# A change to a kernel

A Trainium2 kernel in Tile for eight cores. Each change is traced through the code before it is run; then its result is given, and at the end why.

## The inputs

From the reference program:

~~~python
D_MODEL = 1024
BATCH = 1
SEQ = 2048
DEPTH = 1
N_MIXERS = 4
N_HEADS = 16
HEAD_DIM = D_MODEL // N_HEADS
D_FF = ((8 * D_MODEL // 3 + 127) // 128) * 128
SHORT_CONV_K = 3
CONFORMER_K = 31
FFN_CONV_K = 3
FOX_Q_BLOCK = 128
MOBA_BLOCK = 256
MOBA_TOPK = 3
MOBA_Q_CHUNK = 64
ALIBI_MAX_EXP = 8.0
RMS_EPS = 1e-6
LN_EPS = 1e-5
NEG_INF = -1e30
kernel_name = 'hybrid_interleaved_conv_fox_moba_block'
_drawn_inputs = setup_float32
def setup_float32(seed: int = 0) -> dict:
    key = jax.random.key(0)
    ks = iter(jax.random.split(key, 40))
    f32 = jnp.float32
    D = D_MODEL
    def w(shape, fan_in, mult=1.0):
        return jax.random.normal(next(ks), shape, f32) * (mult * fan_in ** -0.5)
    def gain(shape):
        return 1.0 + 0.02 * jax.random.normal(next(ks), shape, f32)
    def bias(shape):
        return 0.02 * jax.random.normal(next(ks), shape, f32)
    n_a, n_b, n_c, n_d = [len(range(m, DEPTH, N_MIXERS)) for m in range(N_MIXERS)]
    return {
        'x': jax.random.normal(next(ks), (BATCH, SEQ, D), f32),
        'c': jax.random.normal(next(ks), (BATCH, D), f32),
        'ln_mix_g': gain((DEPTH, D)),
        'ln_ffn_g': gain((DEPTH, D)),
        'ada_w': w((DEPTH, D, 6 * D), D, 0.5),
        'ada_b': bias((DEPTH, 6 * D)),
        'ffn_up': w((DEPTH, D, 2 * D_FF), D),
        'ffn_conv': w((DEPTH, FFN_CONV_K, D_FF), FFN_CONV_K),
        'ffn_down': w((DEPTH, D_FF, D), D_FF),
        'sc_in': w((n_a, D, 3 * D), D),
        'sc_conv': w((n_a, SHORT_CONV_K, D), SHORT_CONV_K),
        'sc_out': w((n_a, D, D), D),
        'cf_in': w((n_b, D, 2 * D), D),
        'cf_dw': w((n_b, CONFORMER_K, D), CONFORMER_K),
        'cf_dw_b': bias((n_b, D)),
        'cf_ln_g': gain((n_b, D)),
        'cf_ln_b': bias((n_b, D)),
        'cf_out': w((n_b, D, D), D),
        'fox_in': w((n_c, D, 3 * D + N_HEADS), D),
        'fox_bf': jax.random.uniform(next(ks), (n_c, N_HEADS), f32, 1.0, 4.0),
        'fox_qn': gain((n_c, HEAD_DIM)),
        'fox_kn': gain((n_c, HEAD_DIM)),
        'fox_out': w((n_c, D, D), D),
        'moba_in': w((n_d, D, 3 * D), D),
        'moba_qn': gain((n_d, HEAD_DIM)),
        'moba_kn': gain((n_d, HEAD_DIM)),
        'moba_out': w((n_d, D, D), D),
    }
def setup_float32(seed=0):
    import zlib
    import numpy as np
    out = dict(_drawn_inputs(seed))
    spreads = {}
    factors = {'ln_mix_g': 4.511, 'ln_ffn_g': 39.138}
    for name, (base, spread) in spreads.items():
        noise = np.random.default_rng([zlib.crc32(name.encode()), seed]).standard_normal(out[name].shape)
        drawn = base * np.exp(spread * noise) if base else spread * noise
        out[name] = jnp.asarray(drawn.astype(out[name].dtype))
    for name, factor in factors.items():
        out[name] = (out[name] * factor).astype(out[name].dtype)
    return out
def setup_inputs():
    return {k: jnp.asarray(v).astype(jnp.bfloat16) for k, v in setup_float32(0).items()}
~~~

## The kernel

This version passes the check below.

~~~python
import concourse.bass as bass
import concourse.tile as tile
from concourse import mybir
from concourse.libnrt import PhysicalAddress
from concourse.masks import make_identity
from concourse.replica_groups import get_dma_mask_from_physical, logical_to_physical_core_id
BF = mybir.dt.bfloat16
F32 = mybir.dt.float32
ACT = mybir.ActivationFunctionType
ALU = mybir.AluOpType
D = 1024
DFF = 2816
NJ = DFF // 128
RMS_EPS = 1e-6
GROUPS = [list(range(8))]
PIECES = ((0, 0, 512), (0, 512, 512), (1, 0, 256), (1, 256, 256), (1, 512, 256), (1, 768, 128), (1, 896, 128))
def input_shard_spec():
    return {}
def kernel(tc, ins, outs):
    nc = tc.nc
    x = ins["x"][0]
    out = outs[0][0]
    with (
        tc.sbuf_pool(name="cst", bufs=1) as cst,
        tc.sbuf_pool(name="wk", bufs=1) as wk,
        tc.sbuf_pool(name="tmp", bufs=3) as tmp,
        tc.sbuf_pool(name="wpool", bufs=1) as wp,
        tc.psum_pool(name="psum", bufs=8) as pp,
        tc.manual_schedule(engines={mybir.EngineType.PE, mybir.EngineType.SP}),
    ):
        def psum(dt=F32):
            return pp.tile([128, 512 if dt == F32 else 1024], dt, name="ps", tag="ps")
        def after(load, inst):
            tc.add_manual_dep(
                load.ins, inst.ins.name,
                mybir.DependencyInfo(mybir.DependencyClass.Sync, mybir.DependencyReason.DATA),
                reason="order",
            )
        def to_all(cc, sem, dst, src):
            for arm in tc.SwitchCoreId([mybir.EngineType.Pool], n=128):
                rank = arm.logical % 8
                me = logical_to_physical_core_id(arm.logical)
                peers = [logical_to_physical_core_id(arm.logical - rank + r) for r in range(8)]
                masks = [get_dma_mask_from_physical(me, p) if p != me else 0xFFFF for p in peers]
                free, engines = set(range(16)), {}
                for p, m in sorted(zip(peers, masks), key=lambda pm: bin(pm[1]).count("1")):
                    pick = sorted(e for e in free if m >> e & 1)[:2]
                    free -= set(pick)
                    engines[p] = sum(1 << e for e in pick)
                send = []
                for p in peers:
                    to = PhysicalAddress.from_phys(p)
                    send.append(
                        bass.RemoteDMATransfer(
                            dma_engine_mask=engines[p], src=src,
                            dst=bass.Dst(dst(rank), rid=to.rid, pnc=to.pnc, write_sem=sem.sem),
                        )
                    )
                cc.remote_dma_fused(send)
        c_sb = cst.tile([128, 8], BF, name="c_sb")
        ada1 = cst.tile([128, 8, 256], BF, name="ada1")
        xin = [wk.tile([128, D], BF, name=f"x{t}", tag="e2k", bufs=4) for t in range(2)]
        xh = wk.tile([32, 128], BF, name="xh")
        rows = cst.tile([98, 128], BF, name="rows")
        b1 = cst.tile([2, 128], BF, name="b1")
        b2 = cst.tile([4, 128], BF, name="b2")
        lnm = cst.tile([8, 128], BF, name="lnm")
        ada_w = ins["ada_w"][0].rearrange("(p j) n -> p j n", j=8)
        sc_in = ins["sc_in"][0].rearrange("(k p) n -> p k n", p=128)
        off = {"b": 0, "c": D, "x": 2 * D}
        win = {}
        def load_in(typ, half, q=None, ks=(0, 8)):
            if (typ, half) not in win:
                win[typ, half] = wp.tile([128, 8, 512], BF, name="wbig", tag="wbig", bufs=6)
            o, n = (0, 512) if q is None else (q * 256, 256)
            c0 = off[typ] + half * 512 + o
            k0, k1 = ks
            return nc.sync.dma_start(
                out=win[typ, half][:, k0:k1, o : o + n], in_=sc_in[:, k0:k1, c0 : c0 + n]
            )
        for arm in tc.SwitchCoreId([mybir.EngineType.SP], n=128):
            rank = arm.logical % 8
            r0, c0 = rank * 256, rank * 256
            h0 = (r0 + 2044) % 2048
            nc.sync.dma_start(out=xin[1][:], in_=x[r0 + 128 : r0 + 256, :])
            nc.sync.dma_start(out=c_sb[:], in_=ins["c"][0].rearrange("(p j) -> p j", j=8))
            nc.sync.dma_start(out=xin[0][:], in_=x[r0 : r0 + 128, :])
            nc.sync.dma_start(out=xh[:], in_=x[h0 : h0 + 4, :].rearrange("t (k p) -> (t k) p", p=128))
            nc.sync.dma_start(out=ada1[:, 0:6], in_=ada_w[:, 0:6, c0 : c0 + 256])
            nc.sync.dma_start(out=b1[:], in_=ins["ada_b"][0][c0 : c0 + 256].rearrange("(r c) -> r c", c=128))
            nc.sync.dma_start(out=ada1[:, 6:8], in_=ada_w[:, 6:8, c0 : c0 + 256])
            nc.sync.dma_start(out=lnm[:], in_=ins["ln_mix_g"][0].rearrange("(k p) -> k p", p=128))
            load_in("c", 0, 0)
        pid = nc.vector.partition_id()
        m1 = cst.tile([128, 16], F32, name="m1")
        m2 = cst.tile([32, 128], BF, name="m2")
        xT = wk.tile([128, 8, 272], BF, name="xT")[:, :, 12:272]
        hT = wk.tile([128, 8, 272], BF, name="hT")[:, :, 12:272]
        with tc.collective(replica_groups=GROUPS, shared_outs=[m1[:], m2[:]], sems=2) as cc:
            with tc.manual_schedule(
                engines={mybir.EngineType.DVE, mybir.EngineType.Activation, mybir.EngineType.Pool}
            ):
                warm = cst.tile([128, 256], BF, name="warm")
                nc.vector.memset(warm[:], 0.0)
                ident = cst.tile([128, 128], BF, name="ident")
                make_identity(nc, ident[:])
                identf = cst.tile([128, 128], F32, name="identf")
                ones = cst.tile([128, 128], BF, name="ones")
                nc.vector.memset(ones[:], 1.0 / D)
                mhalf = cst.tile([128, 4], F32, name="mhalf")
                nc.vector.memset(mhalf[:], -0.5)
                maskt = cst.tile([128, 8], F32, name="maskt")
                nc.vector.memset(maskt[:], 1.0)
                nc.vector.memset(maskt[:, 0:1], 0.0)
                mask = cst.tile([128, 1], F32, name="mask")
                nc.vector.tensor_copy(identf[:], ident[:])
                nc.vector.tensor_copy(mask[:], maskt[:, bass.ds(pid, 1)])
                cs = cst.tile([128, 8], BF, name="cs")
                nc.scalar.activation(cs[:], warm[:, 0:8], ACT.Silu)
                ps_w, misc = psum(), psum()
                ps_n = [psum() for _ in range(4)]
                def squares(t, n):
                    junk = tmp.tile([128, 768], BF, name="junk", tag="f4")
                    junk2 = tmp.tile([128, 512], BF, name="junk2", tag="ta")
                    ma = wk.tile([128, 1], F32, name=f"ma{t}")
                    mb = wk.tile([128, 1], F32, name=f"mb{t}")
                    nc.scalar.activation(junk[:, 0:n], xin[t][:, 0:n], ACT.Square, scale=1.0 / 32.0, accum_out=ma[:])
                    nc.vector.scalar_tensor_tensor(
                        junk2[:, 0 : 1024 - n], xin[t][:, n:1024], 1.0 / D, xin[t][:, n:1024], ALU.mult, ALU.mult,
                        accum_out=mb[:],
                    )
                    return ma, mb
                def inv_rms(ma, mb, name):
                    ms = wk.tile([128, 1], F32, name=f"ms_{name}")
                    nc.vector.scalar_tensor_tensor(ms[:], ma[:], RMS_EPS, mb[:], ALU.add, ALU.add)
                    r = wk.tile([128, 1], F32, name=f"r_{name}")
                    nc.gpsimd.tensor_tensor(r[:], ms[:], mhalf[:, 0:1], ALU.pow)
                    return r
                def diag(r, eng=nc.vector):
                    n = r.shape[0]
                    dg = wk.tile([n, n], BF, name=f"dg_{r.name}")
                    made = eng.tensor_scalar(dg[:], ident[0:n, 0:n], r[:], None, ALU.mult)
                    return dg, made
                def raw(t, ps, ks=range(8)):
                    for k in ks:
                        nc.tensor.transpose(
                            ps[:, k * 128 : k * 128 + 128], xin[t][:, k * 128 : (k + 1) * 128], ident[:]
                        )
                def raw_out(t, ps):
                    nc.scalar.activation(
                        xT[:, :, 4 + t * 128 : 132 + t * 128], ps[:].rearrange("p (k t) -> p k t", k=8), ACT.Copy
                    )
                def normed_at(t, k):
                    if k == 0:
                        return ps_w[:, 256 + 128 * t : 384 + 128 * t]
                    at = 256 * (k % 4 // 2) + 128 * t
                    return ps_n[2 * (k // 4) + k % 2][:, at : at + 128]
                def normed(t, dg, ks=range(8)):
                    for k in ks:
                        nc.tensor.matmul(
                            normed_at(t, k),
                            lhsT=xin[t][:, k * 128 : (k + 1) * 128], rhs=dg[:], start=True, stop=True,
                        )
                def halo(c0, rhs):
                    nc.tensor.matmul(misc[:, c0 : c0 + 32], lhsT=xh[:], rhs=rhs, start=True, stop=True)
                    return misc[:, c0 : c0 + 32].rearrange("p (t k) -> p k t", k=8)
                four = wk.tile([32, 4], F32, name="four")
                nc.vector.tensor_reduce(
                    four[:], identf[0:32, 0:32].rearrange("p (t k) -> p t k", k=8), mybir.AxisListType.X, ALU.add
                )
                same = wk.tile([32, 32], F32, name="same")
                nc.vector.tensor_copy(
                    same[:].rearrange("p (t k) -> p t k", k=8), four[:].unsqueeze(2).to_broadcast([32, 4, 8])
                )
                ps_x = [psum(BF), psum(BF)]
                def matvec(js):
                    for h in range(2):
                        for j in js:
                            mv = nc.tensor.matmul(
                                ps_n[3][:, 32 * h : 32 * h + 32], lhsT=ada1[:, j, h * 128 : h * 128 + 128],
                                rhs=cs[:, j : j + 1].to_broadcast([128, 32]),
                                start=False, stop=j == 7, skip_group_check=True,
                            )
                    return mv
                raw(1, ps_x[1])
                sq1 = squares(1, 570)
                nc.scalar.activation(cs[:], c_sb[:], ACT.Silu)
                r1 = inv_rms(*sq1, "1")
                raw(0, ps_x[0], range(6))
                xhT = halo(0, ident[0:32, 0:32])
                sqh = wk.tile([32, 1], F32, name="sqh")
                junkh = wk.tile([32, 128], BF, name="junkh")
                nc.vector.scalar_tensor_tensor(junkh[:], xh[:], 1.0 / D, xh[:], ALU.mult, ALU.mult, accum_out=sqh[:])
                nc.tensor.matmul(ps_n[1][0:32, 0:1], lhsT=same[:], rhs=sqh[:], start=True, stop=True)
                r0 = inv_rms(*squares(0, 600), "0")
                msh = wk.tile([32, 1], F32, name="msh")
                nc.vector.tensor_scalar(msh[:], ps_n[1][0:32, 0:1], RMS_EPS, None, ALU.add)
                nc.scalar.activation(xT[:, :, 0:4], xhT, ACT.Copy)
                rh = wk.tile([32, 1], F32, name="rh")
                nc.gpsimd.tensor_tensor(rh[:], msh[:], mhalf[0:32, 0:1], ALU.pow)
                dg1, _ = diag(r1)
                nc.tensor.matmul(
                    ps_n[3][:, 0:64].rearrange("p (h n) -> p h n", h=2), lhsT=b1[:],
                    rhs=ident[0:2, 0:2].unsqueeze(2).to_broadcast([2, 2, 32]), start=True, stop=False, skip_group_check=True
                )
                m1_soon = matvec(range(6))
                matvec(range(6, 8))
                m1c = cst.tile([128, 2], F32, name="m1c")
                m1_ready = nc.vector.tensor_copy(m1c[:], ps_n[3][:, 0:64].rearrange("p (h n) -> p h n", h=2)[:, :, 0])
                to_all(cc, cc.sems[0], lambda r: m1[:, 2 * r : 2 * r + 2], m1c[:])
                cc.wait_inc(cc.sems[0], 16, acquire=[m1[:]])
                dg0, _ = diag(r0)
                nc.tensor.matmul(misc[:, 96:104], lhsT=lnm[:], rhs=ident[0:8, 0:8], start=True, stop=True)
                gm = cst.tile([128, 8], F32, name="gm")
                nc.vector.tensor_copy(gm[:], misc[:, 96:104])
                dgh, _ = diag(rh)
                normed(1, dg1, (0, 1, 3))
                normed(0, dg0, (0, 1, 3))
                normed(1, dg1, (2,))
                xnhp = halo(32, dgh[:])
                xnh = wk.tile([128, 8, 4], F32, name="xnh")
                nc.scalar.activation(xnh[:], xnhp, ACT.Copy, scale=mask[:])
                normed(1, dg1, (5, 7, 4, 6))
                normed(0, dg0, (2, 5, 7, 4, 6))
                gs1 = cst.tile([128, 8], F32, name="gs1")
                sh1 = m1
                nc.vector.scalar_tensor_tensor(gs1[:], m1[:, 8:16], 1.0, gm[:], ALU.add, ALU.mult)
                sh1m = wk.tile([128, 8], F32, name="sh1m")
                nc.vector.tensor_scalar(sh1m[:], sh1[:, 0:8], mask[:], None, ALU.mult)
                def modulated(k):
                    at = 256 * (k % 4 // 2)
                    src = ps_w[:, 256:512] if k == 0 else ps_n[2 * (k // 4) + k % 2][:, at : at + 256]
                    dst = hT[:, k, 4:260]
                    if k % 2 == 0:
                        nc.vector.tensor_scalar(dst, src, gs1[:, k : k + 1], sh1[:, k : k + 1], ALU.mult, ALU.add)
                    else:
                        nc.scalar.activation(
                            dst, src, ACT.Identity, bias=sh1[:, k : k + 1], scale=gs1[:, k : k + 1]
                        )
                hh = wk.tile([128, 8, 4], F32, name="hh")
                nc.gpsimd.tensor_tensor(hh[:], xnh[:], gs1[:].unsqueeze(2).to_broadcast([128, 8, 4]), ALU.mult)
                nc.gpsimd.tensor_tensor(
                    hT[:, :, 0:4], hh[:], sh1m[:].unsqueeze(2).to_broadcast([128, 8, 4]), ALU.add
                )
                for k in range(8):
                    modulated(k)
                raw_out(1, ps_x[1])
                ident_d = cst.tile([128, 128], BF, name="ident_d")
                nc.vector.tensor_scalar(ident_d[:], ident[:], float(D), None, ALU.mult)
            nc.sync.dma_start(out=rows[0:24], in_=ins["sc_conv"][0].rearrange("t (k p) -> (t k) p", p=128))
            nc.sync.dma_start(out=rows[24:32], in_=ins["ln_ffn_g"][0].rearrange("(k p) -> k p", p=128))
            nc.sync.dma_start(out=rows[32:98], in_=ins["ffn_conv"][0].rearrange("t (k p) -> (t k) p", p=128))
            after(load_in("x", 0, 0, (0, 4)), m1_soon)
            load_in("x", 0, 0, (4, 8))
            load_in("c", 0, 1)
            load_in("x", 0, 1)
            ada2 = wp.tile([128, 8, 512], BF, name="ada2", tag="L8", bufs=4, padded_shape=[128, 8, 528])
            for q in range(2):
                load_in("c", 1, q)
                for ks in ((0, 4), (4, 8)):
                    load_in("x", 1, q, ks)
            pid_sp = nc.sync.partition_id()
            nc.sync.dma_start(
                out=b2[:],
                in_=ins["ada_b"][0][bass.ds(pid_sp * 512 + 2048, 512)].rearrange("(r c) -> r c", c=128),
            )
            nc.sync.dma_start(
                out=ada2[:],
                in_=ada_w[:, :, bass.ds(pid_sp * 512 + 2048, 512)],
            )
            load_in("b", 0)
            for q in range(2):
                load_in("b", 1, q)
            up = ins["ffn_up"][0].rearrange("(k p) n -> p k n", p=128)
            down = ins["ffn_down"][0].rearrange("(k p) n -> p k n", p=128)
            wu = {}
            wd = []
            def load_ffn(qs):
                for q in qs:
                    for typ, o in (("u", 0), ("g", DFF)):
                        w = wp.tile([128, 8, 256], BF, name="wup", tag="wup", bufs=11)
                        nc.sync.dma_start(out=w[:], in_=up[:, :, o + q * 256 : o + q * 256 + 256])
                        wu[typ, q] = w
                    for i in {4: (0,), 5: (1,), 6: (2,), 9: (3,), 10: (4, 5)}.get(q, ()):
                        n = min(4, NJ - 4 * i)
                        w = wp.tile([128, 4, D], BF, name="wbig", tag="wbig", bufs=6)
                        nc.sync.dma_start(out=w[:, :n], in_=down[:, 4 * i : 4 * i + n, :])
                        wd.append(w)
            def mm_in(ps, typ, j, k, a=0, b=260):
                nc.tensor.matmul(
                    ps[:, 0 : b - a], lhsT=win[typ, j // 4][:, k, (j % 4) * 128 : (j % 4) * 128 + 128],
                    rhs=hT[:, k, a:b], start=k == 0, stop=k == 7,
                )
            cv = wp.tile([128, 8, 264], F32, name="cv", tag="L8", bufs=4)[:, :, 0:258]
            def conv_mix(j, pc, px):
                cx = tmp.tile([128, 260], BF, name="cx")
                nc.scalar.activation(cx[:], pc[:, 0:260], ACT.Copy)
                p = tmp.tile([128, 260], F32, name="p", tag="ta")
                nc.vector.tensor_tensor(p[:], px[:, 0:260], cx[:], ALU.mult)
                t1 = tmp.tile([128, 258], F32, name="t1", tag="tb")
                nc.scalar.activation(t1[:], p[:, 2:260], ACT.Copy, scale=cols[:, 16 + j : 17 + j])
                t2 = tmp.tile([128, 258], F32, name="t2", tag="tc")
                nc.vector.scalar_tensor_tensor(t2[:], p[:, 1:259], cols[:, 8 + j : 9 + j], t1[:], ALU.mult, ALU.add)
                nc.vector.scalar_tensor_tensor(cv[:, j, :], p[:, 0:258], cols[:, j : j + 1], t2[:], ALU.mult, ALU.add)
            cols = cst.tile([128, 98], F32, name="cols")
            grp = {("c", j): psum() for j in (0, 1)}
            def first_in(typ, ks):
                for k in ks:
                    for j in (0, 1):
                        mm_in(grp[typ, j], typ, j, k)
            first_in("c", (0, 1))
            raw(0, ps_x[0], range(6, 8))
            raw_out(0, ps_x[0])
            first_in("c", (2,))
            grp.update({("x", j): psum() for j in (0, 1)})
            first_in("x", (0, 1))
            for k in range(3, 8):
                first_in("c", (k,))
                first_in("x", (k - 1,))
            first_in("x", (7,))
            ps_r = psum()
            nc.tensor.matmul(ps_r[:, 0:98], lhsT=rows[:], rhs=ident[0:98, 0:98], start=True, stop=True)
            nc.vector.tensor_copy(cols[:], ps_r[:, 0:98])
            for j in (0, 1):
                conv_mix(j, grp["c", j], grp["x", j])
            for j in range(2, 8):
                pc, px = psum(), psum()
                for k in range(8):
                    mm_in(pc, "c", j, k)
                if j == 7:
                    ps_m2 = psum()
                    for b in range(4):
                        for i in range(8):
                            nc.tensor.matmul(
                                ps_m2[:, b : b + 1], lhsT=ada2[:, i, b * 128 : b * 128 + 128], rhs=cs[:, i : i + 1],
                                start=i == 0, stop=i == 7,
                            )
                    m2c = cst.tile([128, 4], BF, name="m2c")
                    nc.vector.tensor_copy(m2c[:], ps_m2[:, 0:4])
                for k in range(8):
                    mm_in(px, "x", j, k)
                conv_mix(j, pc, px)
                if j == 7:
                    ps_t2 = psum(BF)
                    nc.tensor.transpose(ps_t2[0:4, 0:128], m2c[:], ident[:])
                    m2s = cst.tile([4, 128], BF, name="m2s")
                    m2_ready = nc.vector.tensor_tensor(m2s[:], ps_t2[0:4, 0:128], b2[:], ALU.add)
                    to_all(cc, cc.sems[1], lambda r: m2[4 * r : 4 * r + 4, :], m2s[:])
                    cc.wait_inc(cc.sems[1], 16, acquire=[m2[:]])
                    wout = []
                    sc_out = ins["sc_out"][0].rearrange("(k p) n -> p k n", p=128)
                    for half in range(2):
                        w = wp.tile([128, 8, 512], BF, name=f"wout{half}", tag="L8", bufs=4)
                        for o in (0, 256):
                            c0 = half * 512 + o
                            ld = nc.sync.dma_start(out=w[:, :, o : o + 256], in_=sc_out[:, :, c0 : c0 + 256])
                            if c0 == 256:
                                after(ld, m2_ready)
                        wout.append(w)
                    load_ffn(range(8))
        gat = wk.tile([128, 8, 272], BF, name="gat")[:, :, 14:272]
        spans = ((0, 130), (130, 258))
        def b_block(h, j):
            a, b = spans[h]
            pb = psum()
            for k in range(8):
                mm_in(pb, "b", j, k, a + 2, b + 2)
            return nc.vector.tensor_tensor(gat[:, j, a:b], pb[:, 0 : b - a], cv[:, j, a:b], ALU.mult)
        for j in range(8):
            b_block(0, j)
        for j in range(2):
            b_block(1, j)
        ps_c2 = psum(BF)
        nc.tensor.transpose(ps_c2[:, 0:32], m2[:], ident[0:32, 0:32])
        mod2 = cst.tile([128, 32], F32, name="mod2")
        nc.vector.tensor_copy(mod2[:], ps_c2[:, 0:32])
        gs2 = cst.tile([128, 8], F32, name="gs2")
        nc.vector.scalar_tensor_tensor(gs2[:], mod2[:, 16:24], 1.0, cols[:, 24:32], ALU.add, ALU.mult)
        sh2 = mod2[:, 8:16]
        row2 = nc.dram_tensor("row2", [8, 128], BF)
        nc.gpsimd.dma_start(out=row2[:], in_=m2[24:32, :])
        gt1 = mod2[:, 0:8]
        x1T = wk.tile([128, 8, 272], BF, name="x1T")[:, :, 14:272]
        h2T = wk.tile([128, 8, 272], BF, name="h2T")[:, :, 14:272]
        sqs = [wk.tile([128, 8, 130], BF, name=f"sq{h}") for h in range(2)]
        part = [wk.tile([128, 2, 130], F32, name=f"part{h}") for h in range(2)]
        def out_proj(h, j):
            a, b = spans[h]
            py = psum()
            for k in range(8):
                nc.tensor.matmul(
                    py[:, 0 : b - a], lhsT=wout[j // 4][:, k, (j % 4) * 128 : (j % 4) * 128 + 128],
                    rhs=gat[:, k, a:b], start=k == 0, stop=k == 7,
                )
            nc.vector.scalar_tensor_tensor(
                x1T[:, j, a:b], py[:, 0 : b - a], gt1[:, j : j + 1], xT[:, j, 2 + a : 2 + b], ALU.mult, ALU.add
            )
            nc.scalar.activation(sqs[h][:, j, 0 : b - a], x1T[:, j, a:b], ACT.Square)
            n = b - a
            if j == 3:
                nc.gpsimd.tensor_tensor(
                    part[h][:, :, 0:n], sqs[h][:, 0:2, 0:n], sqs[h][:, 2:4, 0:n], ALU.add
                )
            if j == 5:
                nc.gpsimd.tensor_tensor(
                    sqs[h][:, 4:6, 0:n], part[h][:, :, 0:n], sqs[h][:, 4:6, 0:n], ALU.add
                )
        sh2m = cst.tile([128, 8], F32, name="sh2m")
        nc.vector.tensor_scalar(sh2m[:], sh2, mask[:], None, ALU.mult)
        def spread_diag(r, h):
            diag = wk.tile([128, 128], BF, name=f"diag{h}")
            (nc.gpsimd if h else nc.vector).tensor_scalar(diag[:], ident_d[:], r[:], None, ALU.mult)
            return diag
        def ssq(h):
            s0 = 2 if h == 0 else 0
            ps = psum()
            for j in range(4, 8):
                nc.tensor.matmul(ps[:, 0:1], lhsT=sqs[h][:, j, s0 : s0 + 128], rhs=ones[:, 0:1], start=j == 4, stop=j == 7)
            if h == 0:
                nc.tensor.matmul(ps[:, 8:16], lhsT=ones[:], rhs=sqs[0][:, 4:8, 0:2], start=True, stop=True)
            ms = wk.tile([128, 1], F32, name=f"n_ms{h}")
            r = wk.tile([128, 1], F32, name=f"n_r{h}")
            nc.vector.tensor_scalar(ms[:], ps[:, 0:1], RMS_EPS, None, ALU.add)
            nc.gpsimd.tensor_tensor(r[:], ms[:], mhalf[:, 0:1], ALU.pow)
            if h == 1:
                return r
            diag = spread_diag(r, 0)
            if h == 0:
                mb = wk.tile([128, 2], F32, name="n_mb")
                nc.vector.tensor_reduce(
                    mb[:], ps[:, 8:16].rearrange("p (k t) -> p t k", k=4), mybir.AxisListType.X, ALU.add
                )
                mbe = wk.tile([128, 2], F32, name="n_mbe")
                nc.vector.tensor_scalar(mbe[:], mb[:], RMS_EPS, None, ALU.add)
                rb = wk.tile([128, 2], F32, name="rb")
                nc.gpsimd.tensor_tensor(rb[:], mbe[:], mhalf[:, 0:2], ALU.pow)
            return diag, rb
        def spread(diag, h):
            ps = psum()
            nc.tensor.matmul(ps[:, 0:128], lhsT=ones[:], rhs=diag[:], start=True, stop=True)
            bs = wk.tile([128, 128], F32, name=f"bs{h}")
            nc.scalar.activation(bs[:], ps[:, 0:128], ACT.Copy)
            return ps, bs
        def before(r):
            u = wk.tile([128, 8, 2], F32, name="u")
            first = nc.vector.tensor_tensor(
                u[:], x1T[:, :, 0:2], r[:].unsqueeze(1).to_broadcast([128, 8, 2]), ALU.mult
            )
            after(first, last_gat)
            v = wk.tile([128, 8, 2], F32, name="v")
            nc.vector.scalar_tensor_tensor(
                v[:], u[:], mask[:], gs2[:].unsqueeze(2).to_broadcast([128, 8, 2]), ALU.mult, ALU.mult
            )
            nc.vector.tensor_tensor(
                h2T[:, :, 0:2], v[:], sh2m[:].unsqueeze(2).to_broadcast([128, 8, 2]), ALU.add
            )
        def modulate(h, k, bc):
            a, b = (2, 130) if h == 0 else spans[1]
            on_pool = k in ((5, 7) if h == 0 else (1, 3, 5, 7))
            t = tmp.tile([128, 128], F32, name="hp" if on_pool else "hn", bufs=3)
            if on_pool:
                nc.gpsimd.tensor_tensor(t[:], x1T[:, k, a:b], bc[1][:], ALU.mult)
                if h == 0:
                    nc.scalar.activation(
                        h2T[:, k, a:b], t[:], ACT.Identity, bias=sh2[:, k : k + 1], scale=gs2[:, k : k + 1]
                    )
                else:
                    nc.gpsimd.tensor_scalar(
                        h2T[:, k, a:b], t[:], gs2[:, k : k + 1], sh2[:, k : k + 1], ALU.mult, ALU.add
                    )
            else:
                nc.vector.scalar_tensor_tensor(
                    t[:], x1T[:, k, a:b], gs2[:, k : k + 1], bc[0][:, 0:128], ALU.mult, ALU.mult
                )
                nc.scalar.activation(h2T[:, k, a:b], t[:], ACT.Identity, bias=sh2[:, k : k + 1])
        res = wk.tile([128, 2, D], BF, name="res")
        def x1_nat(k):
            nc.sync.dma_start_transpose(out=res[:, :, k * 128 : k * 128 + 128], in_=x1T[:, k, 2:258])
        act = [wk.tile([128, 256], BF, name=f"act{j}") for j in range(NJ)]
        def mm_u(pu, j, k, a, n):
            q, o = j // 2, (j % 2) * 128
            nc.tensor.matmul(
                pu[:, 0 : n + 2], lhsT=wu["u", q][:, k, o : o + 128], rhs=h2T[:, k, a : a + n + 2],
                start=k == 0, stop=k == 7,
            )
        def mm_g(pg, j, k, a, n):
            q, o = j // 2, (j % 2) * 128
            nc.tensor.matmul(
                pg[:, 0:n], lhsT=wu["g", q][:, k, o : o + 128], rhs=h2T[:, k, a + 2 : a + n + 2],
                start=k == 0, stop=k == 7,
            )
        def glu(j, a, n, pu, pg):
            w = [cols[:, 32 + 22 * i + j : 33 + 22 * i + j] for i in range(3)]
            t1 = tmp.tile([128, 256], F32, name="f1", tag="ta")
            nc.scalar.activation(t1[:, :n], pu[:, 2 : n + 2], ACT.Copy, scale=w[2])
            t2 = tmp.tile([128, 256], F32, name="f2", tag="tb")
            nc.vector.scalar_tensor_tensor(t2[:, :n], pu[:, 1 : n + 1], w[1], t1[:, :n], ALU.mult, ALU.add)
            t3 = tmp.tile([128, 256], F32, name="f3", tag="tc")
            last = nc.vector.scalar_tensor_tensor(t3[:, :n], pu[:, 0:n], w[0], t2[:, :n], ALU.mult, ALU.add)
            s = tmp.tile([128, 256], F32, name="f4", tag="f4")
            nc.scalar.activation(s[:, :n], t3[:, :n], ACT.Silu)
            nc.vector.tensor_tensor(act[j][:, a : a + n], pg[:, 0:n], s[:, :n], ALU.mult)
            return last
        def ffn(j, a, n, aside=None):
            pu, pg = psum(), psum()
            for k in range(8):
                mm_u(pu, j, k, a, n)
            if aside:
                aside()
            for k in range(8):
                mm_g(pg, j, k, a, n)
            glu(j, a, n, pu, pg)
        def ffn_pair(j0, a, n, aside=None):
            ps = [(psum(), psum()) for _ in range(2)]
            for k in range(8):
                if aside and k == 6:
                    aside()
                for i in range(2):
                    mm_u(ps[i][0], j0 + i, k, a, n)
                    mm_g(ps[i][1], j0 + i, k, a, n)
            return [glu(j0 + i, a, n, *ps[i]) for i in range(2)]
        SPLIT = 8
        for j in range(8):
            out_proj(0, j)
        for j in range(2, 4):
            b_block(1, j)
        with tc.high_priority():
            diag_a, rb = ssq(0)
        for j in range(4, 8):
            last_gat = b_block(1, j)
        bc_a = spread(diag_a, 0)
        for j in range(8):
            out_proj(1, j)
            if j == 0:
                before(rb)
            modulate(0, j, bc_a)
        half_b = []
        def ssq_b():
            with tc.high_priority():
                half_b.append(ssq(1))
        for k in range(8):
            x1_nat(k)
        load_ffn(range(8, NJ // 2))
        gt2 = wk.tile([128, D], BF, name="gt2", tag="e2k", bufs=4)
        ld = nc.gpsimd.dma_start(out=gt2[:], in_=row2[:].rearrange("r c -> (r c)").unsqueeze(0).to_broadcast([128, D]))
        after(ld, last_gat)
        ffn_pair(0, 0, 128, ssq_b)
        ffn(2, 0, 128)
        bc_b = []
        diag_b = spread_diag(half_b[0], 1)
        def spread_b():
            with tc.high_priority():
                bc_b.extend(spread(diag_b, 1))
        for j in range(3, SPLIT):
            ffn(j, 0, 128)
            if j == 3:
                spread_b()
            for k in {3: (1, 3, 5, 7, 0, 2), 4: (4, 6)}.get(j, ()):
                modulate(1, k, bc_b)
        for j in range(2):
            ffn(j, 128, 128)
        for j in range(2, SPLIT):
            ffn(j, 128, 128)
        for j in range(SPLIT, NJ):
            ffn(j, 0, 256)
        land = [wp.tile([128, 7 * 512], BF, name=f"land{b}", tag="L8", bufs=4) for b in range(4)]
        nc.vector.tensor_copy(land[0][:, 0:1], act[18][:, 255:256])
        with tc.collective(replica_groups=GROUPS, shared_outs=[b[:] for b in land], sems=len(PIECES) - 1) as cc:
            last = PIECES[-1]
            tail = [wp.tile([128, 16, 128], BF, name="wup", tag="wup", bufs=11) for _ in range(2)]
            for i, w in enumerate(wd):
                n = min(4, NJ - 4 * i)
                nc.gpsimd.tensor_tensor(
                    tail[i // 4][:, (i % 4) * 4 : (i % 4) * 4 + n, :], w[:, 0:n, 896:1024],
                    gt2[:, 896:1024].unsqueeze(1).to_broadcast([128, n, 128]), ALU.mult,
                )
            for t, c0, n in PIECES:
                ps = psum()
                if (t, c0, n) == last:
                    nc.tensor.matmul(ps[:, :n], lhsT=x1T[:, 7, 130:258], rhs=ident[:], start=True, stop=False)
                    for j in range(NJ):
                        nc.tensor.matmul(
                            ps[:, :n], lhsT=act[j][:, 128:256], rhs=tail[j // 16][:, j % 16, :],
                            start=False, stop=j == NJ - 1,
                        )
                    nc.vector.tensor_copy(res[:, t, c0 : c0 + n], ps[:, :n])
                    continue
                for j in range(NJ):
                    nc.tensor.matmul(
                        ps[:, :n], lhsT=act[j][:, t * 128 : t * 128 + 128],
                        rhs=wd[j // 4][:, j % 4, c0 : c0 + n], start=j == 0, stop=j == NJ - 1,
                    )
                for i in range(0, n, 256):
                    m, c = min(n, 256), c0 + i
                    o = tmp.tile([128, 256], F32, name="o", tag="ta")
                    nc.vector.tensor_tensor(
                        o[:, :m], ps[:, i : i + m], gt2[:, c : c + m], ALU.mult
                    )
                    nc.vector.tensor_tensor(res[:, t, c : c + m], o[:, :m], res[:, t, c : c + m], ALU.add)
            def sem_of(i):
                return min(i, len(PIECES) - 2)
            def landing(i):
                t, c0, n = PIECES[i]
                if n == 128:
                    return whole(t, 768, 256)[:, :, c0 - 768 : c0 - 640]
                return whole(t, c0, n)
            def whole(t, c0, n):
                at = 7 * (c0 % 512)
                return land[2 * t + c0 // 512][:, at : at + 7 * n].rearrange("p (r n) -> p r n", r=7)
            out_r = out.rearrange("(r t p) f -> t p r f", t=2, p=128)
            for arm in tc.SwitchCoreId([mybir.EngineType.Pool, mybir.EngineType.SP, mybir.EngineType.Activation], n=128):
                rank = arm.logical % 8
                root = logical_to_physical_core_id(arm.logical - rank)
                if rank == 0:
                    cc.wait_entry_barrier(synchronizes=[b[:] for b in land])
                    total = sum(
                        bin(get_dma_mask_from_physical(logical_to_physical_core_id(arm.logical + r), root)).count("1")
                        for r in range(1, 8)
                    )
                    for i, sem in enumerate(cc.sems):
                        parts = [p for p in range(len(PIECES)) if sem_of(p) == i]
                        cc.wait_inc(sem, total * len(parts), acquire=[landing(p) for p in parts])
                    for t, c0, n in PIECES[:-2] + ((1, 768, 256),):
                        nc.scalar.dma_start(out=out_r[t][:, 0, c0 : c0 + n], in_=res[:, t, c0 : c0 + n])
                        nc.sync.dma_start(out=out_r[t][:, 1:8, c0 : c0 + n], in_=whole(t, c0, n))
                else:
                    me = logical_to_physical_core_id(arm.logical)
                    to = PhysicalAddress.from_phys(root)
                    for i, (t, c0, n) in enumerate(PIECES):
                        cc.remote_dma(
                            landing(i)[:, rank - 1, :], res[:, t, c0 : c0 + n], remote_sem=cc.sems[sem_of(i)],
                            pid=to.pnc, routing_id=to.rid, dma_engine_mask=get_dma_mask_from_physical(me, root),
                        )
~~~

## The check

Each version is built for the chip and then run in the instruction-level simulator with its race detector on. The run must end, and the outputs must be finite and agree with the reference within bounds. A version can fail by a data race, a semaphore race, a deadlock, NaN or inf, wrong values, a read of memory that it has not written, or a refusal by the build. The simulator fills memory that was never written with NaN and refuses most reads of bytes that still belong to an earlier tile. Tile gives a tile its slot at its first write; tiles of one tag take their slots in the order in which the code first writes them, while other ready work may be reordered; a deadlock over slots is found when the kernel is built.

## Change 1, to the kernel above

~~~diff
--- before.py
+++ after.py
@@ -82,15 +82,15 @@
             rank = arm.logical % 8
             r0, c0 = rank * 256, rank * 256
             h0 = (r0 + 2044) % 2048
+            nc.sync.dma_start(out=xh[:], in_=x[h0 : h0 + 4, :].rearrange("t (k p) -> (t k) p", p=128))
             nc.sync.dma_start(out=xin[1][:], in_=x[r0 + 128 : r0 + 256, :])
             nc.sync.dma_start(out=c_sb[:], in_=ins["c"][0].rearrange("(p j) -> p j", j=8))
+            nc.sync.dma_start(out=ada1[:, 0:4], in_=ada_w[:, 0:4, c0 : c0 + 256])
+            nc.sync.dma_start(out=b1[:], in_=ins["ada_b"][0][c0 : c0 + 256].rearrange("(r c) -> r c", c=128))
+            nc.sync.dma_start(out=ada1[:, 4:8], in_=ada_w[:, 4:8, c0 : c0 + 256])
             nc.sync.dma_start(out=xin[0][:], in_=x[r0 : r0 + 128, :])
-            nc.sync.dma_start(out=xh[:], in_=x[h0 : h0 + 4, :].rearrange("t (k p) -> (t k) p", p=128))
-            nc.sync.dma_start(out=ada1[:, 0:6], in_=ada_w[:, 0:6, c0 : c0 + 256])
-            nc.sync.dma_start(out=b1[:], in_=ins["ada_b"][0][c0 : c0 + 256].rearrange("(r c) -> r c", c=128))
-            nc.sync.dma_start(out=ada1[:, 6:8], in_=ada_w[:, 6:8, c0 : c0 + 256])
             nc.sync.dma_start(out=lnm[:], in_=ins["ln_mix_g"][0].rearrange("(k p) -> k p", p=128))
-            load_in("c", 0, 0)
+            load_in("c", 0, 0, (0, 5))
         pid = nc.vector.partition_id()
         m1 = cst.tile([128, 16], F32, name="m1")
         m2 = cst.tile([32, 128], BF, name="m2")
@@ -182,51 +182,50 @@
                                 start=False, stop=j == 7, skip_group_check=True,
                             )
                     return mv
-                raw(1, ps_x[1])
-                sq1 = squares(1, 570)
-                nc.scalar.activation(cs[:], c_sb[:], ACT.Silu)
-                r1 = inv_rms(*sq1, "1")
-                raw(0, ps_x[0], range(6))
-                xhT = halo(0, ident[0:32, 0:32])
                 sqh = wk.tile([32, 1], F32, name="sqh")
                 junkh = wk.tile([32, 128], BF, name="junkh")
                 nc.vector.scalar_tensor_tensor(junkh[:], xh[:], 1.0 / D, xh[:], ALU.mult, ALU.mult, accum_out=sqh[:])
                 nc.tensor.matmul(ps_n[1][0:32, 0:1], lhsT=same[:], rhs=sqh[:], start=True, stop=True)
-                r0 = inv_rms(*squares(0, 600), "0")
+                xhT = halo(0, ident[0:32, 0:32])
+                raw(1, ps_x[1])
+                sq1 = squares(1, 570)
                 msh = wk.tile([32, 1], F32, name="msh")
                 nc.vector.tensor_scalar(msh[:], ps_n[1][0:32, 0:1], RMS_EPS, None, ALU.add)
-                nc.scalar.activation(xT[:, :, 0:4], xhT, ACT.Copy)
                 rh = wk.tile([32, 1], F32, name="rh")
                 nc.gpsimd.tensor_tensor(rh[:], msh[:], mhalf[0:32, 0:1], ALU.pow)
-                dg1, _ = diag(r1)
+                nc.scalar.activation(cs[:], c_sb[:], ACT.Silu)
+                r1 = inv_rms(*sq1, "1")
+                dgh, _ = diag(rh)
                 nc.tensor.matmul(
                     ps_n[3][:, 0:64].rearrange("p (h n) -> p h n", h=2), lhsT=b1[:],
                     rhs=ident[0:2, 0:2].unsqueeze(2).to_broadcast([2, 2, 32]), start=True, stop=False, skip_group_check=True
                 )
-                m1_soon = matvec(range(6))
-                matvec(range(6, 8))
+                matvec(range(4))
+                xnhp = halo(32, dgh[:])
+                m1_soon = matvec(range(4, 8))
+                dg1, _ = diag(r1)
                 m1c = cst.tile([128, 2], F32, name="m1c")
-                m1_ready = nc.vector.tensor_copy(m1c[:], ps_n[3][:, 0:64].rearrange("p (h n) -> p h n", h=2)[:, :, 0])
+                nc.vector.tensor_copy(m1c[:], ps_n[3][:, 0:64].rearrange("p (h n) -> p h n", h=2)[:, :, 0])
                 to_all(cc, cc.sems[0], lambda r: m1[:, 2 * r : 2 * r + 2], m1c[:])
+                nc.scalar.activation(xT[:, :, 0:4], xhT, ACT.Copy)
+                xnh = wk.tile([128, 8, 4], F32, name="xnh")
+                nc.scalar.activation(xnh[:], xnhp, ACT.Copy, scale=mask[:])
+                normed(1, dg1, (0, 1, 3, 2))
+                r0 = inv_rms(*squares(0, 600), "0")
+                raw(0, ps_x[0], range(4))
+                nc.tensor.matmul(misc[:, 96:104], lhsT=lnm[:], rhs=ident[0:8, 0:8], start=True, stop=True)
+                normed(1, dg1, (5, 7, 4, 6))
                 cc.wait_inc(cc.sems[0], 16, acquire=[m1[:]])
-                dg0, _ = diag(r0)
-                nc.tensor.matmul(misc[:, 96:104], lhsT=lnm[:], rhs=ident[0:8, 0:8], start=True, stop=True)
                 gm = cst.tile([128, 8], F32, name="gm")
                 nc.vector.tensor_copy(gm[:], misc[:, 96:104])
-                dgh, _ = diag(rh)
-                normed(1, dg1, (0, 1, 3))
-                normed(0, dg0, (0, 1, 3))
-                normed(1, dg1, (2,))
-                xnhp = halo(32, dgh[:])
-                xnh = wk.tile([128, 8, 4], F32, name="xnh")
-                nc.scalar.activation(xnh[:], xnhp, ACT.Copy, scale=mask[:])
-                normed(1, dg1, (5, 7, 4, 6))
-                normed(0, dg0, (2, 5, 7, 4, 6))
+                raw(0, ps_x[0], range(4, 6))
                 gs1 = cst.tile([128, 8], F32, name="gs1")
                 sh1 = m1
                 nc.vector.scalar_tensor_tensor(gs1[:], m1[:, 8:16], 1.0, gm[:], ALU.add, ALU.mult)
                 sh1m = wk.tile([128, 8], F32, name="sh1m")
                 nc.vector.tensor_scalar(sh1m[:], sh1[:, 0:8], mask[:], None, ALU.mult)
+                dg0, _ = diag(r0)
+                normed(0, dg0, (0, 1, 3, 2, 5, 7, 4, 6))
                 def modulated(k):
                     at = 256 * (k % 4 // 2)
                     src = ps_w[:, 256:512] if k == 0 else ps_n[2 * (k // 4) + k % 2][:, at : at + 256]
@@ -247,11 +246,12 @@
                 raw_out(1, ps_x[1])
                 ident_d = cst.tile([128, 128], BF, name="ident_d")
                 nc.vector.tensor_scalar(ident_d[:], ident[:], float(D), None, ALU.mult)
+            after(load_in("c", 0, 0, (5, 8)), m1_soon)
+            load_in("x", 0, 0, (0, 4))
+            load_in("x", 0, 0, (4, 8))
             nc.sync.dma_start(out=rows[0:24], in_=ins["sc_conv"][0].rearrange("t (k p) -> (t k) p", p=128))
             nc.sync.dma_start(out=rows[24:32], in_=ins["ln_ffn_g"][0].rearrange("(k p) -> k p", p=128))
             nc.sync.dma_start(out=rows[32:98], in_=ins["ffn_conv"][0].rearrange("t (k p) -> (t k) p", p=128))
-            after(load_in("x", 0, 0, (0, 4)), m1_soon)
-            load_in("x", 0, 0, (4, 8))
             load_in("c", 0, 1)
             load_in("x", 0, 1)
             ada2 = wp.tile([128, 8, 512], BF, name="ada2", tag="L8", bufs=4, padded_shape=[128, 8, 528])
~~~

### Trace

1. Hunks in order.
 - SP arm: `xh` is loaded first, `ada1` splits 0:4 / 4:8 instead of 0:6 / 6:8, and `xin[0]` moves after `ada1`. `load_in("c", 0, 0)` now covers k 0:5 only (tag "wbig").
 - Prologue: of the halo statistics (banks `ps_n[1]` and `misc`), `sqh`, the same-matmul and `halo(0)` move ahead of the tile-1 work, `msh` and `rh` ahead of `r1`, and `dgh` ahead of `dg1`.
 - Matvec splits 4/4 with `halo(32, ...)` between (banks `ps_n[3]`, `misc`). `m1_soon` now comes from the second half, and the name `m1_ready` goes.
 - After `to_all`: `xT` and `xnh` copies, `normed(1)`, `squares(0)`, part of `raw(0)` and the `lnm` matmul now precede `cc.wait_inc`; `dg0` and `normed(0)` come after `sh1m`.
 - SP tail: k 5:8 of "c" carries the `after`, then the "x" loads, then `rows`.

2. Names. `m1_ready` has no reader: the other `after` calls use `m1_soon`, `m2_ready` and `last_gat`. `m1_soon = matvec(range(4, 8))` is bound before `after(load_in("c", 0, 0, (5, 8)), m1_soon)`. `dgh` is made after `rh` and before `halo(32, dgh[:])`; `mask` is written in the setup lines. All names are bound before use.

3. Load coverage. `ada1` 0:4 and 4:8 give all 8 rows. The window of "c" half 0, columns 0:256, gets k 0..4 and 5..7, eight in all; `load_in("c", 0, 1)` still fills columns 256:512. First trip `first_in("c", (0, 1))` reads k 0 and 1 from the first load; the last, k=7, reads the second. The order of first writes of "wbig" is still c0, x0, c1, x1, and of "e2k" still `xin[1]`, `xin[0]`. DMA count in an arm stays 9.

4. Can the SP wait close a cycle? SP's load of k 5:8 waits for the last matvec matmul. That needs `ada1`, `b1`, `c_sb`, and, because PE is in program order, `halo(32)`, hence `xh`, and `raw(1)`, hence `xin[1]`. Every one of those loads is in the arm, before the wait. Nothing PE needs by then is queued behind it: `rows`, "x" and the rest are read later. No cycle.

5. Engine orders in the prologue.
 - PE: same-matmul, halo(0), raw(1), b1, matvec 0-3, halo(32), matvec 4-7, normed(1) first four, raw(0) 0-3, lnm, normed(1) rest, raw(0) 4-5, normed(0).
 - DVE: `sqh`, `mb1`, `msh`, `ms_1`, `dgh`, `dg1`, `m1c`, `mb0`, `ms_0`, `gm`, `gs1`, `sh1m`, `dg0`.
 - Pool: `rh`, `r_1`, send, `r_0`, then the wait as written.
 - ACT: Square 1, Silu, `xT` halo, `xnh`, Square 0.
 Is there a back edge? `halo(32)` needs `dgh`, which needs `rh`, which needs `msh`, which needs the first PE matmul. `m1c` needs matvec 4-7, which needs `dgh`, earlier on DVE. The lnm matmul needs the `misc` reads of ACT, which need halo(32). `dg0` needs `r_0`, which sits before the wait and needs only `ms_0`. Every edge points forward.

6. Does the exchange across cores hang? The send reads `m1c` only, so each core sends without needing its peers' `m1`. The counter sees 8 senders with 2 engine picks each, 16, as in `wait_inc(cc.sems[0], 16, ...)`. Only Pool's pow for `r0` lies between as a Pool operation. The readers of `m1` (`gs1`, `sh1m`, `modulated`) are all written after the wait with `acquire=[m1[:]]`. `m1c` is not rewritten, so the sends read stable bytes.

7. Accumulation bits in `ps_n[3]`. The b1 matmul has `start=True`; matvec adds with `start=False`. By the Trainium skill's PSUM page, another `first_mm` in the same bank and quadrants would clear the group's bits. The only inserted matmul, `halo(32)`, writes `misc`, another tile and therefore another bank. The writes of k=5 and 7 to `ps_n[3]` come after matvec 4-7, and after `m1c` in text order. So the 64 columns hold b1 plus all 8 products when read.

8. `ps_n[1]`: the sum of squares lies in [0:32, 0:1]. `normed(1)` k=1 writes columns 128:256 and `normed(0)` k=1 writes 0:128. The reader `msh` is written before both, so the tracked order holds; the skill's collision rule on PE write against VectorE read of one bank is met by that dependence within one tensor. There is no open accumulation there.

9. `misc`: halo(0) columns 0:32, halo(32) columns 32:64, lnm 96:104, each start and stop. `xT`'s halo copy is now after halo(32) has written the bank. Are columns 0:32 still good? `first_mm` clears bits, not data, and the columns are disjoint. ACT's reads and the PE writes touch one tile, so they are serialised. `gm` follows the lnm matmul.

10. Coverage of `modulated`. normed(1): 0,1,3,2 then 5,7,4,6, eight; normed(0): 0,1,3,2,5,7,4,6, eight. For k=6, `ps_n[2]` 256:384 (t=0) and 384:512 (t=1) are both written before `src` 256:512 is read. `raw(0)` covers 0:4, 4:6 and later 6:8 before `raw_out(0, ...)`. Complete.

11. PSUM slots. Eight tiles take eight slots, now in first-write order `ps_n[1]`, `misc`, `ps_x[1]`, `ps_n[3]`, `ps_w`, `ps_n[0]`, `ps_x[0]`, `ps_n[2]`. `grp` needs two, then two more. Only `ps_x[0]` depends on later PE work; the other seven are freed by `modulated`, `raw_out(1)`, `gm` and `xnh`, none of which waits for `first_in`. "c" j=0,1 and "x" j=0,1 therefore get slots.

12. Operands. `dgh` is 32×32 with a scalar at partition 0, and all halo operands start at partition 0 as well. `tmp` tags "f4" and "ta" see two junk tiles against three slots. `rows` is loaded before the `ps_r` matmul that reads it.

13. Weighing: nothing failed. The riskiest new access is ACT's late read of `misc` columns 0:32 past halo(32); `nc.tensor.matmul(misc[:, c0 : c0 + 32], ...)` with c0=32 leaves those columns intact and is ordered with the read by the shared tile. Next is the split matvec, closed by halo writing another bank. The forecast is a pass.

Verdict before the run: it passes the check (chance of passing: 91 in 100).

### Result

The version passed the check.

## Why change 1 passed

A near version read memory that it had not written, or went out of bounds:

~~~text
concourse.bass_interp.WorkerFailure: Worker process crashed during simulation: 1 (exit code 1), 2 (exit code 1), 3 (exit code 1), 4 (exit code 1), 5 (exit code 1), 6 (exit code 1), 7 (exit code 1), 8 (exit code 1)
Worker 1 raised RuntimeError: Attempt to read data for sbuf tensor wbig_129 (id: 15) accessed memory that's uninitialized
(The other workers' errors are in this exception's `raised`, and on stderr.)
~~~

From that version to this one:

~~~diff
--- before.py
+++ after.py
@@ -247,9 +247,10 @@
                 ident_d = cst.tile([128, 128], BF, name="ident_d")
                 nc.vector.tensor_scalar(ident_d[:], ident[:], float(D), None, ALU.mult)
+            after(load_in("c", 0, 0, (5, 8)), m1_soon)
+            load_in("x", 0, 0, (0, 4))
+            load_in("x", 0, 0, (4, 8))
             nc.sync.dma_start(out=rows[0:24], in_=ins["sc_conv"][0].rearrange("t (k p) -> (t k) p", p=128))
             nc.sync.dma_start(out=rows[24:32], in_=ins["ln_ffn_g"][0].rearrange("(k p) -> k p", p=128))
             nc.sync.dma_start(out=rows[32:98], in_=ins["ffn_conv"][0].rearrange("t (k p) -> (t k) p", p=128))
-            after(load_in("x", 0, 0, (0, 4)), m1_soon)
-            load_in("x", 0, 0, (4, 8))
             load_in("c", 0, 1)
             load_in("x", 0, 1)
~~~

The easiest break is coverage of the "c" half-0 window. The change cuts its load to `load_in("c", 0, 0, (0, 5))`, so columns 0:256 of k 5, 6 and 7 have no writer in the core arm. `first_in("c", (k,))` reads them for k = 5, 6, 7, because `for k in range(3, 8)` runs through `mm_in`, which takes `win[typ, j // 4][:, k, ...]` for j 0 and 1.

The line that supplies them is `after(load_in("c", 0, 0, (5, 8)), m1_soon)`: 5 + 3 = 8 rows. It is written before those matmuls, so Tile orders the read behind the load.

The near version differs only in the order of the "x" loads against `rows`, in the `after(..., m1_soon)`, which there holds the first "x" load, and in this load of k 5:8, which it lacks. Its message says that sbuf tensor `wbig_129` was read while uninitialized; it prints that error for worker 1 and reports that all eight workers crashed. The message gives no rows or instruction; the tile must be `win["c", 0]`, since the load of k 5:8 is the only differing line that writes further bytes, and the "x" loads there already cover k 0:8. The rule comes from the check: a version can fail by a read of memory that it has not written.

The other risks close in the code: `halo(32, ...)` writes `misc`, not the open group in `ps_n[3]`, and every reader of `m1` follows `cc.wait_inc(cc.sems[0], 16, acquire=[m1[:]])`.

On a chip. No chip run of this version is shown, and a pass in the simulator leaves that open.

The trace in hindsight. Step 3 decided it: rows 0..4 and 5..7 make eight, the count the near version misses.

Step 11 is right in "now in first-write order `ps_n[1]`, `misc`, `ps_x[1]`, `ps_n[3]`, `ps_w`, `ps_n[0]`, `ps_x[0]`, `ps_n[2]`". `normed(1, dg1, (0, 1, 3, 2))` writes k=2 to `ps_n[0]`, and `raw(0, ps_x[0], range(4))` follows, so that order is right up to there; k=5 and 7 go to `ps_n[3]`, k=4 to `ps_n[2]`, also right. "Only `ps_x[0]` depends on later PE work" holds too: its release waits for `raw(0, ps_x[0], range(6, 8))`, after `first_in("c", (0, 1))`, which needs only two slots.

Step 5 is false in one detail: it puts the wait in Pool's order, but `cc.wait_inc` by default executes nothing and holds no engine; this core's later accesses to `m1` wait for the count. Its conclusion that no edge points back stands. The pass settles the slot and cycle doubts of steps 4 and 11.

To carry over. When a change shortens a load to part of a tile's rows, find the load that writes the remaining rows and check that it is written before the first matmul that reads them.
